# A change to a kernel

A Trainium2 kernel in raw Bass. Each change is traced through the code before it is run; then its result is given, and at the end why.

## The inputs

From the reference program:

~~~python
D_MODEL = 1024
BATCH = 1
SEQ = 512
DEPTH = 1
N_HEADS = 16
HEAD_DIM = 64
N_KV = 4
HPG = N_HEADS // N_KV
ATTN_DIM = N_HEADS * HEAD_DIM
KV_DIM = N_KV * HEAD_DIM
CMP_BLOCK = 32
CMP_STRIDE = 16
CMP_HIDDEN = 256
SEL_BLOCK = 64
N_SEL = 16
WINDOW = 512
Q_BLOCK = 128
FORCE_BONUS = 1e4
LRU_WIDTH = 1024
LRU_BLOCKS = 16
LRU_BW = LRU_WIDTH // LRU_BLOCKS
CONV_W = 4
LRU_C = 8.0
D_FF = -(-8 * D_MODEL // 768) * 256
IN_DIM = ATTN_DIM + 6 * KV_DIM + 3 * N_HEADS + 2 * LRU_WIDTH + 2 * D_MODEL
EPS = 1e-6
DEPTH_2 = 2
CHUNK = 64
QBLK = 128
POOL_WIDTH = D_MODEL
POOL_GROUPS = 4
POOL_GROUP = POOL_WIDTH // POOL_GROUPS
POOL_WINDOWS = (2, 4, 8, 16)
DIFF_QK_DIM = 128
DIFF_V_DIM = 2 * DIFF_QK_DIM
DIFF_HEADS = D_MODEL // DIFF_V_DIM
DIFF_QK_WIDTH = DIFF_HEADS * 2 * DIFF_QK_DIM
DIFF_V_WIDTH = DIFF_HEADS * DIFF_V_DIM
ROT_DIM = DIFF_QK_DIM // 4
ROPE_THETA = 500000.0
N_BRANCHES = 2
IN_WIDTH = POOL_WIDTH + 2 * DIFF_QK_WIDTH + DIFF_V_WIDTH + N_BRANCHES * D_MODEL
def setup_inputs(seed=0):
    out = dict(first_inputs(seed))
    for name, value in second_inputs(seed + 1).items():
        if name != "x":
            out[name + "_2"] = value
    return out
def setup_inputs(seed=0):
    import zlib
    import numpy as np
    out = dict(_drawn_inputs(seed))
    spreads = {}
    factors = {'norm1_g': 4.325,
     'q_norm_g': 8.0,
     'k_norm_g': 8.0,
     'cmp_pos_k': 8.0,
     'cmp_b1_k': 8.0,
     'cmp_b2_k': 21.795,
     'cmp_b1_v': 23.353,
     'cmp_b2_v': 8.0,
     'lru_ba': 8.0,
     'lru_bi': 8.0,
     'norm2_g': 3.099,
     'norm1_g_2': 2.991,
     'q_norm_g_2': 7.037,
     'k_norm_g_2': 6.734,
     'lam_k1_2': 3.096,
     'subln_g_2': 35.154,
     'pool_scale_2': 5.596,
     'norm2_g_2': 3.45}
    for name, (base, spread) in spreads.items():
        noise = np.random.default_rng([zlib.crc32(name.encode()), seed]).standard_normal(out[name].shape)
        drawn = base * np.exp(spread * noise) if base else spread * noise
        out[name] = __import__('jax').numpy.asarray(drawn.astype(out[name].dtype))
    for name, factor in factors.items():
        out[name] = (out[name] * factor).astype(out[name].dtype)
    return out
~~~

## The kernel

This version passes the check below. Parts that the changes do not touch are left out, as marked.

~~~python
from contextlib import ExitStack
import numpy as np
import concourse.bass as bass
from concourse import mybir
F32 = mybir.dt.float32
F32R = mybir.dt.float32r
ALU = mybir.AluOpType
ACT = mybir.ActivationFunctionType
AX = mybir.AxisListType
P = 128
T = 512
TT = T // P
D = 1024
KT = D // P
# ... lines 15 to 82 left out
    at = CONST["edge"].start
# ... lines 84 to 91 left out
class Steps:
    def __init__(self, sem, names):
        self.sem, self.names = sem, {x: i for i, x in enumerate(names)}
    def at(self, n, name=None):
        return n * len(self.names) + (len(self.names) if name is None else self.names[name] + 1)
# ... lines 97 to 108 left out
def build(nc, a, out):
    with ExitStack() as ctx:
# ... lines 111 to 159 left out
        qz = pl(2, 2, T, dt=F32R)
# ... lines 161 to 235 left out
        psA = pb("psA", 2, T)
        psS = pb("psS", 2, T)
# ... lines 238 to 277 left out
        qi_act = steps("query_hi", ["head0", "head1"])
        q_pe = steps("query_sums", ["sum"])
# ... lines 280 to 282 left out
        us_pe = steps("unit_scores", ["s0", "s1", "s2", "s3"])
        um_dve = steps("unit_maxima", ["max0", "max1", "max2", "max3", "neg"])
        ue_act = steps("unit_exps", ["e0", "e1", "e2", "e3"])
        ug_dve = steps("unit_gates", ["rec", "gate"])
        up_dve1 = steps("unit_probabilities", ["k0", "k1", "k2", "k3"])
        ut_pe = steps("unit_transposed", ["all"])
# ... lines 289 to 292 left out
        cm_dve = steps("compressed_maxima", ["add", "max", "sub"])
# ... lines 294 to 306 left out
        lr_dve = steps("lru_vector", ["tap0", "tap1", "tap2", "tap3", "lo", "w0", "w1", "one", "rec", "ratio",
                                      "ix", "b", "scan", "out", "out_lo"])
# ... lines 309 to 353 left out
        def _(sp):
            def load(c, s, parts, dst=None, settle=False):
# ... lines 356 to 360 left out
                for lo, hi, src in parts:
                    sp.dma_start(slot[:, lo:hi, :] if dst is None else dst(slot, lo), src).then_inc(wload[s], 16)
# ... lines 363 to 457 left out
        def _(pool):
# ... lines 459 to 474 left out
            def bias_of(n, hd, c=False):
                h = CONST["slope"].start + n + 8 * hd
                dst, name = (cbias, "cdist") if c else (bias, "dist")
                dist = con[:, CONST[name]]
                nc.gpsimd.tensor_tensor(dst[:, hd, :], dist, con[:, h:h + 1].broadcast_to(list(dist.shape)), ALU.mult).then_inc(b_pool.sem, 1)
            def query_lo(n):
                pool.wait_ge(b_pool.sem, b_pool.at(n, "head1" if n == 0 else "compressed1"))
                for hd in range(2):
                    rows = slice(hd * HD, (hd + 1) * HD)
                    pool.wait_ge(qi_act.sem, qi_act.at(n, f"head{hd}"))
                    nc.gpsimd.tensor_tensor(qz[rows, hd, 1, :], h_t[rows, :], hi_f(qz[rows, hd, 0, :]), ALU.subtract).then_inc(ql_pool.sem, 1)
                    pool.wait_ge(ql_pool.sem, ql_pool.at(n, f"lo{hd}"))
# ... lines 487 to 496 left out
            for n in range(8):
                if n < 6:
                    split_query(n + 2)
                if n < 7:
                    pool.wait_ge(um_dve.sem, um_dve.at(4 * n + 1, "max3"))
                    bias_of(n + 1, 0)
                    pool.wait_ge(cm_dve.sem, cm_dve.at(n, "add"))
                    bias_of(n + 1, 0, True)
                    bias_of(n + 1, 1, True)
                    query_lo(n + 1)
                    pool.wait_ge(um_dve.sem, um_dve.at(4 * n + 3, "max3"))
                    bias_of(n + 1, 1)
            with pool.Fori(C_LRU // RAW, C_ALL // RAW) as i:
                for s in range(RAW):
                    split(i * RAW + s, i, s)
        def tail_pe(pe, chunk, free, proj, norm, c0, t0, src, k, n, ff):
            with pe.Fori(0, 4) as i:
                for s in range(2):
                    proj(c0 + i * 2 + s, t0 + i * 2 + s, s, lambda h, kt: src[:, h, kt, :])
            norm(k, n + 7)
            with pe.Fori(0, FT) as i:
                for s in range(2):
                    proj(c0 + 8 + i * 2 + s, t0 + 8 + i * 2 + s, s)
            pe.wait_ge(ff_dve.sem, ff_dve.at(ff + FT - 1))
            settled(pe)
            c1, t1 = c0 + 8 + 2 * FT, t0 + 8 + 2 * FT
            with pe.Fori(0, 4) as i:
                for m in range(2):
                    free(t1 + i * 2 + m)
                    for q in range(3):
                        s = 3 * m + q
                        chunk(c1 + i * 6 + s, s, psA[:, m, :], lambda h, kt: hid[:, h, q * KT + kt, :],
                              min(KT, FT - q * KT), q == 0, q == 2)
            norm(k + 1, n + 15)
        def attention_pe(pe, free, three, compressed, compressed_norm):
            mm = nc.tensor.matmul
            def query(n, kts):
                if kts[0] == 0:
                    if n < 2:
                        pe.wait_ge(drained.sem, drained.at(T_CMP + n))
                    else:
                        free(T_Q + n)
                    if n:
                        pe.wait_ge(q_dve.sem, q_dve.at(n - 1, "newton"))
                    pe.wait_ge(wsplit.sem, wsplit.at(C_Q + n))
                for kt in kts:
                    i = three(psA[:, n % 2, :], lambda h: wsp[:, n % 2, h, kt, :], lambda h: xg[:, h, kt, :], kt == 0, kt == KT - 1, True)
                if kts[-1] == KT - 1:
# ... lines 545 to 550 stand in the diff
                if U % 4 == 0 and 0 in xs:
                    pe.wait_ge(ql_pool.sem, ql_pool.at(n))
                for x in xs:
# ... lines 554 to 561 stand in the diff
                    three(psS[:, x % 2, 0:w], lambda h: qz[:, hd, h, qt * P:(qt + 1) * P],
                          lambda h: kn[:, br, n // 4, h, 0:w], True, True).then_inc(us_pe.sem, 1)
            def transposes(U):
                if U:
                    pe.wait_ge(ul_dve.sem, ul_dve.at(U - 1))
                for qt in range(TT):
                    pe.wait_ge(up_dve1.sem, up_dve1.at(U, f"k{qt}"))
                    for kt in range(qt + 1):
                        to = PT_AT[kt] + (qt - kt) * P
                        i = nc.tensor.transpose(psT[:, to // T, to % T:to % T + P],
                                                Pm[:, U % 2, P_AT[qt] + kt * P:P_AT[qt] + (kt + 1) * P], ident)
                i.then_inc(ut_pe.sem, 1)
            def values(U):
                n, hd, br = U // 4, U % 4 // 2, U % 2
                if br == 0 and U:
                    pe.wait_ge(ol_dve.sem, ol_dve.at(U // 2 - 1))
                pe.wait_ge(ul_dve.sem, ul_dve.at(U))
                for kt in range(TT):
                    w = T - kt * P
                    i = three(psO[:, kt * P:T], lambda h: vtok[:, br, h, kt, n // 4 * P:(n // 4 + 1) * P],
                              lambda h: PT[:, h, PT_AT[kt]:PT_AT[kt] + w], br == 0 and kt == 0, False, True)
# ... lines 583 to 591 stand in the diff
                pe.wait_ge(cp_dve.sem, cp_dve.at(n))
                if n < 7:
                    pe.wait_ge(q_dve.sem, q_dve.at(n + 1, "newton"))
                for qt in range(TT):
                    i = nc.tensor.transpose(psA[0:HD, n % 2, qt * P:(qt + 1) * P],
                                            Pc[:, qt, :, :].rearrange("p h n -> p (h n)"), ident)
                i.then_inc(ct_pe.sem, 1)
            def c_values(n, hd):
                pe.wait_ge(cl_dve.sem, cl_dve.at(n))
                three(psO[:, :], lambda h: vc[:, h, n // 4, :], lambda h: PTc[h][:, :], False, True, True).then_inc(cv_pe.sem, 1)
            x4 = range(4)
            query(0, range(KT))
            pe.wait_ge(drained.sem, drained.at(T_CMP + 1))
            query_sums(0)
            compressed()
            query(1, range(KT))
            pe.wait_ge(kv_dve.sem, kv_dve.at(0, "v"))
            scores(0, (0, 1))
            compressed_norm()
            scores(0, (2, 3))
# ... lines 612 to 644 stand in the diff
            def chunk(c, s, dst, rhs, kts=KT, first=True, last=True):
                pe.wait_ge(wsplit.sem, wsplit.at(c))
                w = wsp[:, s % SPLIT]
                for kt in range(kts):
                    for n, (wh, xh) in enumerate(((0, 0), (0, 1), (1, 0))):
                        i = mm(dst, w[:, wh, kt, :], rhs(xh, kt), start=first and kt == 0 and n == 0,
                               stop=last and kt == kts - 1 and n == 2)
                i.then_inc(used.sem, 1)
            def free(t):
                pe.wait_ge(drained.sem, drained.at(t - 2))
            def rhs_x(h, kt):
                return xg[:, h, kt, :]
            def proj(c, t, s, rhs=rhs_x):
                free(t)
                chunk(c, s, psA[:, s % 2, :], rhs)
            def three(dst, lh, rh, start=False, stop=False, skip=False):
                for n, (x, y) in enumerate(((0, 0), (0, 1), (1, 0))):
                    i = mm(dst, lh(x), rh(y), start=start and n == 0, stop=stop and n == 2, skip_group_check=skip)
                return i
            def norm(k, n):
                pe.wait_ge(res_dve.sem, res_dve.at(n))
                mm(psO[:, :], ones, acc[:, :], start=True, stop=True).then_inc(nm_pe.sem, 1)
            def headnorm(n, sums, w=T):
                pe.wait_ge(hn_act.sem, hn_act.at(n, "square"))
                mm(psO[:, 0:w], sums, h_sq[:, 0:w], start=True, stop=True).then_inc(hn_pe.sem, 1)
            def headnorm2(n, x):
                if x:
                    pe.wait_ge(h2_dve.sem, h2_dve.at(n * 4 + (x - 1), "newton"))
                pe.wait_ge(h2_act.sem, h2_act.at(n * 4 + x, "square"))
                mm(psO[:, :], ones, sq[:, x % 2, :], start=True, stop=True).then_inc(h2_pe.sem, 1)
            def values2(n, x):
                pe.wait_ge(v2_raw.sem, v2_raw.at(n * 2 + x))
                for t in range(TT):
                    i = nc.tensor.transpose(psT[:, x, t * P:(t + 1) * P], raw2[:, 4 + x, t * P:(t + 1) * P], ident)
                i.then_inc(v2_pe.sem, 1)
            def scores2(n):
                pe.wait_ge(h2_lo.sem, h2_lo.at(n * 4 + 3))
                for c in range(2):
                    for x, qt in enumerate((3, 2, 1, 0)):
                        if c or x >= 2:
                            pe.wait_ge(a2_dve.sem, a2_dve.at(n, f"max{c}_{x - 2}" if x >= 2 else f"max0_{x + 2}"))
                        three(psS[:, x % 2, 0:P * (qt + 1)], lambda h: qk2[:, c, h, qt * P:(qt + 1) * P],
# ... lines 687 to 696 left out
            def products2(n):
                pe.wait_ge(a2_dve.sem, a2_dve.at(n, "lo"))
                for d in range(2):
                    for kt in range(TT):
                        w = T - kt * P
                        i = three(psS[:, d, kt * P:T], lambda h: vtok2[:, h, kt, d * P:(d + 1) * P],
# ... lines 703 to 711 left out
            for f in range(KT):
# ... lines 713 to 716 left out
                for t in range(TT):
                    i = nc.tensor.transpose(psA[:, f % 2, t * P:(t + 1) * P], xin[:, t, f * P:(f + 1) * P], ident)
# ... lines 719 to 725 left out
            nc.tensor.transpose(psS[:, 1, 0:PAR_N], prow[0:PAR_N, :], con[0:PAR_N, 0:PAR_N]).then_inc(su_pe.sem, 1)
            nc.tensor.transpose(psS[:, 1, 256:256 + 2 * PAR2_N], prow2[0:2 * PAR2_N, :],
                                con[0:2 * PAR2_N, 0:2 * PAR2_N]).then_inc(su_pe.sem, 1)
            pe.wait_ge(cg_dve.sem, cg_dve.at(0, "gw_lo"))
            for kt in range(KT):
                i = three(psS[0:48, 0, :], lambda h: gw[:, h, kt, :], lambda h: xg[:, h, kt, :], kt == 0, kt == KT - 1)
# ... lines 732 to 749 left out
            for kv, bank in enumerate((psA, psS)):
                for s in range(4):
# ... lines 752 to 754 left out
                    chunk(C_CMP + 4 * kv + s, s, bank[:, m, 0:160].rearrange("p (g n) -> p g n", n=32),
                          lambda h, kt: E[:, kv, h, :, half * KT + kt:half * KT + kt + 249:8],
                          first=half == 0, last=half == 1)
# ... lines 758 to 765 left out
            def compressed():
                pe.wait_ge(drained.sem, drained.at(T_CMP + 3))
                for kt in range(2):
                    i = three(psS[:, 0, 0:P], lambda h: w2[:, 0, h, kt, :], lambda h: hidr[:, 0, h, kt, :], kt == 0, kt == 1)
                for g in range(GROUPS):
                    for kt in range(2):
                        i = three(psS[0:32, 1, 256 + g * HD:256 + (g + 1) * HD],
# ... lines 773 to 778 left out
            attention_pe(pe, free, three, compressed, compressed_norm)
            pe.wait_ge(lw_dve.sem, lw_dve.at(0))
            with pe.Fori(0, KT) as m:
# ... lines 782 to 785 left out
                for w in range(2):
                    three(psS[:, w, :], lambda h: bd[:, h, w, :], lambda h: xcr[:, h, :], True, True).then_inc(lr_pe.sem, 1)
# ... lines 788 to 796 left out
            with pe.Fori(0, LAYERS) as l:
# ... lines 798 to 840 left out
                for g in range(4):
                    c, t = c0 + (L_PW + g), t0 + (U_PW + 2 * g)
                    pe.wait_ge(wsplit.sem, wsplit.at(c))
                    for m in range(2):
                        free(t + m)
                        for k in range(2):
                            i = three(psA[:, m, :], lambda x: wsp[:, g % SPLIT, x, 2 * k + m, :],
# ... lines 848 to 862 left out
        def _(dve):
# ... lines 864 to 869 left out
            def drain(c, t, s, dst):
                dve.wait_ge(used.sem, used.at(c))
                v.scalar_tensor_tensor(dst, psA[:, s % 2, :], -0.5, c_rs[:, :], ALU.mult, ALU.mult).then_inc(drained.sem, 1)
            def flat(b):
                return b[:, :, :, :].rearrange("p h k t -> p h (k t)")
            def residual(n, m, s, gain, add, c=None):
                x = xT[:, :, :].rearrange("p k t -> p (k t)")[:, bass.ds(m * T, T)]
                g2 = flat(xg)
                if add:
                    dve.wait_ge(used.sem, used.at(c))
                    v.tensor_tensor(x, x, psA[:, s, :], ALU.add).then_inc(drained.sem, 1)
# ... lines 881 to 883 left out
                if not add and n:
                    dve.wait_ge(res_dve.sem, res_dve.at(n - 1))
                dve.wait_ge(res_act.sem, res_act.at(n, "square"))
                v.tensor_tensor(acc[:, :], acc[:, :], sq[:, s, :], ALU.add).then_inc(res_dve.sem, 1)
            def norm(k):
                dve.wait_ge(nm_act.sem, nm_act.at(k))
                v.scalar_tensor_tensor(n_b[:, :], psO[:, :], D * EPS, n_r2[:, :], ALU.add, ALU.mult).then_inc(nm_dve.sem, 1)
# ... lines 891 to 895 left out
            def headnorm(n, src, gain, dst_lo, dst_hi, dim, w=T):
                dve.wait_ge(hn_act.sem, hn_act.at(n, "root2"))
                v.scalar_tensor_tensor(n_b[:, 0:w], psO[:, 0:w], dim * EPS, n_r2[:, 0:w], ALU.add, ALU.mult).then_inc(hn_dve.sem, 1)
# ... lines 899 to 906 left out
            def setup_copy(f):
                dve.wait_ge(su_pe.sem, 2 + f)
                v.tensor_copy(xT[:, f, :], psA[:, f % 2, :]).then_inc(drained.sem, 1)
# ... lines 910 to 945 left out
            link(v.tensor_copy(par[:, KT:], psS[:, 1, KT:PAR_N]))
            link(v.tensor_copy(par2[:, 0:2 * PAR2_N], psS[:, 1, 256:256 + 2 * PAR2_N]))
# ... lines 948 to 953 left out
            v.scalar_tensor_tensor(gsc[0:48, :], psS[0:48, 0, :], -0.5, c_rs[0:48, :], ALU.mult, ALU.mult).then_inc(cg_dve.sem, 1)
# ... lines 955 to 969 left out
            for n in range(4):
                kv, m = n // 2, n % 2
                dve.wait_ge(used.sem, used.at(C_CMP + 2 * n + 1))
                bank = (psA, psS)[kv]
                v.tensor_tensor(bcol[:, n:n + 1], bank[:, m, P:P + 1], pcol("b1v" if kv else "b1k", m), ALU.add).then_inc(ch_dve.sem, 1)
                dve.wait_ge(ch_act.sem, ch_act.at(n))
                v.tensor_tensor(hidr[:, kv, 1, m], hidc[:, m, :], hi_f(hidr[:, kv, 0, m]), ALU.subtract).then_inc(drained.sem, 1)
            def query(n):
                drain(C_Q + n, T_Q + n, n, qraw[:, :])
            def query_norm(n):
                dve.wait_ge(qr_act.sem, qr_act.at(n))
                v.scalar_tensor_tensor(n_b[:, :], psA[:, (n + 1) % 2, :], HD * EPS, n_r2[:, :], ALU.add, ALU.mult).then_inc(q_dve.sem, 1)
                dve.wait_ge(q_dve.sem, q_dve.at(n, "newton"))
                v.scalar_tensor_tensor(n_b[:, :], n_b[:, :], 3.0, n_r0[:, :], ALU.subtract, ALU.mult).then_inc(q_dve.sem, 1)
                dve.wait_ge(q_dve.sem, q_dve.at(n, "scale"))
                if n:
                    dve.wait_ge(ql_pool.sem, ql_pool.at(n - 1))
                v.scalar_tensor_tensor(h_t[:, :], qraw[:, :], pcol("qg"), n_b[:, :], ALU.mult, ALU.mult).then_inc(q_dve.sem, 1)
            def maxima(U, xs):
                n, hd, o = U // 4, U % 4 // 2, 32 * (U % 2)
                dve.wait_ge(b_pool.sem, b_pool.at(n, f"head{hd}"))
                for x in xs:
                    qt = TT - 1 - x
                    w = P * (qt + 1)
                    dve.wait_ge(us_pe.sem, us_pe.at(U, f"s{x}"))
                    v.tensor_tensor_reduce(out=Pm[:, U % 2, P_AT[qt]:P_AT[qt] + w], in0=bias[:, hd, T - w:T],
                                           in1=psS[:, x % 2, 0:w], scale=1.0, scalar=-3e38, op0=ALU.add,
                                           op1=ALU.max, accum_out=st[:, o + qt:o + qt + 1]).then_inc(um_dve.sem, 1)
                if 3 in xs:
                    dve.wait_ge(um_dve.sem, um_dve.at(U, "max3"))
                    v.tensor_scalar(st[:, o + 4:o + 8], st[:, o:o + 4], -HD ** -0.5, None, ALU.mult).then_inc(um_dve.sem, 1)
            def probabilities(U):
                n, hd, br, o = U // 4, U % 4 // 2, U % 2, 32 * (U % 2)
                dve.wait_ge(ue_act.sem, ue_act.at(U))
                v.reciprocal(st[:, o + 12:o + 16], st[:, o + 8:o + 12]).then_inc(ug_dve.sem, 1)
                dve.wait_ge(ug_dve.sem, ug_dve.at(U, "rec"))
                g = 3 * (n + 8 * hd) + 1 + br
                v.tensor_tensor(st[:, o + 16:o + 20].unsqueeze(2), st[:, o + 12:o + 16].unsqueeze(2), gates[:, :, g:g + 1],
                                ALU.mult).then_inc(ug_dve.sem, 1)
                dve.wait_ge(ug_dve.sem, ug_dve.at(U))
                for qt in range(TT):
                    pq = Pm[:, U % 2, P_AT[qt]:P_AT[qt] + P * (qt + 1)]
                    v.tensor_scalar(pq, pq, st[:, o + 16 + qt:o + 17 + qt], None, ALU.mult).then_inc(up_dve1.sem, 1)
            def lo(U):
                dve.wait_ge(uh_act.sem, uh_act.at(U))
                v.tensor_tensor(PT[:, 1, :], psT[:, :, :].rearrange("p b t -> p (b t)")[:, 0:1280], hi_f(PT[:, 0, :]),
                                ALU.subtract).then_inc(ul_dve.sem, 1)
            pcq = Pc[:, :, :, :].rearrange("p q h n -> p h q n")
            def per_row(o):
                return cst[:, o:o + 8].rearrange("p (h q o) -> p h q o", h=2, o=1).broadcast_to([P, 2, TT, 32])
# ... lines 1020 to 1026 stand in the diff
                dve.wait_ge(cm_dve.sem, cm_dve.at(n, "max"))
                v.tensor_tensor(pcq, pcq, per_row(0), ALU.subtract).then_inc(cm_dve.sem, 1)
            def c_probabilities(n):
                def step(i, name):
                    i.then_inc(cp_dve.sem, 1)
                    dve.wait_ge(cp_dve.sem, cp_dve.at(n, name))
                dve.wait_ge(ce_act.sem, ce_act.at(n))
                mask = con[:, CONST["cmask"]].rearrange("p (q n) -> p q n", n=32).unsqueeze(1).broadcast_to([P, 2, TT, 32])
                step(v.tensor_tensor(pcq, pcq, mask, ALU.mult), "mask")
                step(v.tensor_reduce(cst[:, 8:16].rearrange("p (h q) -> p h q", h=2), pcq, AX.X, ALU.add), "sum")
                step(v.tensor_scalar(cst[:, 16:24], cst[:, 8:16], 1e-30, None, ALU.max), "guard")
                step(v.reciprocal(cst[:, 24:32], cst[:, 16:24]), "rec")
                gt = gates[:, :, :].rearrange("p q (h m r) -> p h q m r", h=2, r=3)[:, :, :, n, 0:1]
                step(v.tensor_tensor(cst[:, 32:40].rearrange("p (h q o) -> p h q o", h=2, o=1),
                                     cst[:, 24:32].rearrange("p (h q o) -> p h q o", h=2, o=1), gt, ALU.mult), "gate")
                v.tensor_tensor(pcq, pcq, per_row(32), ALU.mult).then_inc(cp_dve.sem, 1)
            def c_lo(n):
                dve.wait_ge(ch_act2.sem, ch_act2.at(n))
                v.tensor_tensor(PTc[1][0:HD, :], psA[0:HD, n % 2, :], hi_f(PTc[0][0:HD, :]), ALU.subtract).then_inc(cl_dve.sem, 1)
            def out_lo(n, hd):
# ... lines 1047 to 1060 stand in the diff
                v.memset(qz[HD - hd * HD:P - hd * HD, hd, :, :].bitcast(F32), 0.0).then_inc(pad_dve.sem, 1)
                v.memset(PTc[hd][HD:P, :].bitcast(F32), 0.0).then_inc(pad_dve.sem, 1)
            query(0)
            query_norm(0)
            dve.wait_ge(kv_pe.sem, 1)
            v.tensor_scalar(kcraw[:, :], psS[:, 0, 0:P], pcol("b2k"), None, ALU.add).then_inc(kv_dve.sem, 1)
            v.tensor_tensor(vcraw[0:32], psS[0:32, 1, 256:512].rearrange("p (g d) -> p g d", d=HD),
                            b2v[0:32, :].unsqueeze(1).broadcast_to([32, GROUPS, HD]), ALU.add).then_inc(kv_dve.sem, 1)
            dve.wait_ge(kv_dve.sem, kv_dve.at(0, "v"))
            dve.wait_ge(pad_dve.sem, pad_dve.at(0, "vc"))
            def diagonal(h, b):
                return vc[32 * b:32 * b + 32, h, :, b * HD:(b + 1) * HD]
            for b in range(2):
                v.tensor_copy(diagonal(0, b), vcraw[0:32, b::2, :]).then_inc(kv_dve.sem, 1)
            for b in range(2):
                dve.wait_ge(kv_dve.sem, kv_dve.at(0, f"v_hi{b}"))
                if b:
                    v.tensor_copy(vcraw2[32:64], vcraw[0:32]).then_inc(kv_dve.sem, 1)
                    dve.wait_ge(kv_dve.sem, kv_dve.at(0, "v_moved"))
                src = (vcraw, vcraw2)[b][32 * b:32 * b + 32, b::2, :]
                v.tensor_tensor(diagonal(1, b), src, hi_f(diagonal(0, b)), ALU.subtract).then_inc(kv_dve.sem, 1)
            query(1)
            dve.wait_ge(ql_pool.sem, ql_pool.at(0))
# ... lines 1084 to 1103 stand in the diff
            dve.wait_ge(cv_pe.sem, cv_pe.at(15))
            link(v.memset(acc[:, :], 0.0))
            lam = par[:, PAR["lam"]]
            z, f1, f2, f3 = (small[:, 16 + 8 * j:24 + 8 * j] for j in range(4))
            v.scalar_tensor_tensor(z, lam, -1.0, lam, ALU.mult, ALU.max).then_inc(sp_dve.sem, 1)
            dve.wait_ge(sp_act.sem, 1)
            link(v.tensor_scalar(f1, z, 2.0, None, ALU.add))
            link(v.reciprocal(f2, f1))
            link(v.tensor_tensor(f1, z, f2, ALU.mult))
            link(v.tensor_tensor(f2, f1, f1, ALU.mult))
            link(v.tensor_scalar(f3, f2, 1.0 / 19, None, ALU.mult))
            for odd in (17, 15, 13, 11, 9, 7, 5, 3):
                link(v.scalar_tensor_tensor(f3, f3, 1.0 / odd, f2, ALU.add, ALU.mult))
            link(v.scalar_tensor_tensor(f3, f3, 1.0, f1, ALU.add, ALU.mult))
            link(v.tensor_scalar(f1, lam, -8.0, 0.0, ALU.mult, ALU.max))
            link(v.scalar_tensor_tensor(small[:, 0:8], f3, 16.0, f1, ALU.mult, ALU.add))
            link(v.tensor_scalar(small[:, 8:16], small[:, 0:8], -1.0, None, ALU.mult))
            v.memset(bd[:, :, :, :].bitcast(F32), 0.0).then_inc(lw_dve.sem, 1)
            v.memset(lx[:, 0:3], 0.0).then_inc(lw_dve.sem, 1)
            dve.wait_ge(lw_dve.sem, lw_dve.at(0))
            dve.wait_ge(lw_in, 32)
            def col(name, i):
                return par[:, bass.ds(i + PAR[name].start, 1)]
            r_, i_, t_, a_, u_ = lt
            s_, o_ = t_, i_
            with dve.Fori(0, KT) as m:
                def step(i):
                    i.then_inc(lr_dve.sem, 1)
                def own(name):
                    dve.wait_ge(lr_dve.sem, lr_dve.at(m, name))
                def act(name):
                    dve.wait_ge(lr_act.sem, lr_act.at(m, name))
                c, t = C_LRU + m * 4, T_LRU + m * 4
                drain(c, t, 0, lx[:, 3:T + 3])
                dve.wait_ge(drained.sem, drained.at(t))
                step(v.tensor_scalar(xc[:, :], lx[:, 3:T + 3], col("cw", m + 3 * KT), col("cb", m), ALU.mult, ALU.add))
                for k in range(3):
                    own(f"tap{k}")
                    step(v.scalar_tensor_tensor(xc[:, :], lx[:, 2 - k:T + 2 - k], col("cw", m + (2 - k) * KT), xc[:, :],
                                                ALU.mult, ALU.add))
                drain(c + 1, t + 1, 1, gl[:, :])
# ... lines 1145 to 1153 left out
                step(v.tensor_scalar(u_[:, :], t_[:, :], 1.0, None, ALU.add))
# ... lines 1155 to 1160 left out
                v.tensor_tensor(mixT[:, :, :].rearrange("p k t -> p (k t)")[:, bass.ds(m * T, T)], mg[:, :], psA[:, 1, :],
# ... lines 1162 to 1166 left out
                step(v.tensor_tensor_scan(o_[:, :], a_[:, :], u_[:, :], 0.0, ALU.mult, ALU.add))
# ... lines 1168 to 1172 left out
                own("out_lo")
            mrgf, mixf = flat(attnT), mixT[:, :, :].rearrange("p k t -> p (k t)")
            with dve.Fori(0, KT) as m:
# ... lines 1176 to 1180 left out
                v.tensor_tensor(gl[:, :], mg[:, :], psA[:, 1, :], ALU.mult).then_inc(drained.sem, 1)
                dve.wait_ge(drained.sem, drained.at(t + 1))
                v.tensor_tensor(xc[:, :], gl[:, :], mixf[:, at], ALU.add).then_inc(mx_dve.sem, 1)
# ... lines 1184 to 1212 left out
            def rotated2(n, x):
# ... lines 1214 to 1222 left out
                v.tensor_tensor(raw2[r32, x, :], raw2[r32, x, :], rot[r32, :], ALU.add).then_inc(h2_rot.sem, 1)
            def headnorm2(n, x):
                c = n * 4 + x
                dve.wait_ge(h2_root.sem, h2_root.at(c, "root2"))
                v.scalar_tensor_tensor(n_b[:, :], psO[:, :], QK2 * EPS, n_r2[:, :], ALU.add, ALU.mult).then_inc(h2_dve.sem, 1)
# ... lines 1228 to 1240 left out
            def softmax2(n):
# ... lines 1242 to 1245 left out
                for c in range(2):
                    o = 32 * c
                    for x, qt in enumerate((3, 2, 1, 0)):
# ... lines 1249 to 1251 left out
                        step(v.tensor_tensor_reduce(out=Pm2[:, c, P_AT[qt]:P_AT[qt] + w], in0=con2[:, CON2["chunk"]][:, T - w:T],
                                                    in1=psS[:, x % 2, 0:w], scale=1.0, scalar=-3.3e38, op0=ALU.add, op1=ALU.max,
# ... lines 1254 to 1265 left out
                for qt in range(TT):
                    at = slice(P_AT[qt], P_AT[qt] + P * (qt + 1))
                    own(f"scale{qt}")
                    step(v.scalar_tensor_tensor(Pm2[:, 0, at], Pm2[:, 1, at], st2[:, 48 + qt:49 + qt], Pm2[:, 0, at], ALU.mult, ALU.add))
# ... lines 1270 to 1273 left out
            def out2(n, h):
                dve.wait_ge(a2_act.sem, a2_act.at(n, "root2"))
                v.scalar_tensor_tensor(n_b[:, :], psT[:, 2, :], V2 * EPS, n_r2[:, :], ALU.add, ALU.mult).then_inc(a2_dve.sem, 1)
# ... lines 1277 to 1284 left out
            with dve.Fori(0, LAYERS) as l:
# ... lines 1286 to 1351 left out
                def pool2(m):
# ... lines 1353 to 1358 left out
                    for k in range(g + 1):
                        dst, b = (ya, yb)[k % 2], 1 << k
                        lo = 2 * b - 1
                        upool(v.tensor_tensor(dst[:, lo:T + 16], src[:, lo:T + 16], src[:, lo - b:T + 16 - b], ALU.add))
# ... lines 1363 to 1381 left out
                for m in range(KT):
                    dve.wait_ge(used.sem, used.at(c0 + (L_PW + m // 2)))
                    v.tensor_scalar(poolT[:, m, :], psA[:, m % 2, :], layer_col("ps", m), None, ALU.mult).then_inc(drained.sem, 1)
# ... lines 1385 to 1387 left out
                with dve.Fori(0, KT) as m:
# ... lines 1389 to 1396 left out
                    v.tensor_tensor(mt2[:, :], mg2[:, 0, :], mg2[:, 1, :], ALU.add).then_inc(m2_dve.sem, 1)
# ... lines 1398 to 1404 left out
        def _(act):
# ... lines 1406 to 1467 left out
            for n in range(4):
                kv, m = n // 2, n % 2
                act.wait_ge(ch_dve.sem, n + 1)
                bank = (psA, psS)[kv]
                ac(hidc[:, m, :], bank[:, m, 0:P], ACT.Gelu_apprx_tanh, bias=bcol[:, n:n + 1]).then_inc(ch_act.sem, 1)
                act.wait_ge(ch_act.sem, ch_act.at(n, "gelu"))
                ac(hidr[:, kv, 0, m], hidc[:, m, :], ACT.Copy).then_inc(ch_act.sem, 1)
            logexp()
            def query_square(n):
                act.wait_ge(drained.sem, drained.at(T_Q + n))
                ac(h_sq[:, :], qraw[:, :], ACT.Square).then_inc(qs_act.sem, 1)
            def query_roots(n):
                act.wait_ge(q_pe.sem, q_pe.at(n))
                roots(psA[:, (n + 1) % 2, :], HD, qr_act, n)
            def query_hi(n):
                act.wait_ge(q_dve.sem, q_dve.at(n, "apply"))
                for hd in range(2):
                    rows = slice(hd * HD, (hd + 1) * HD)
                    ac(qz[rows, hd, 0, :], h_t[rows, :], ACT.Copy).then_inc(qi_act.sem, 1)
            def exps(U):
                o = 32 * (U % 2)
                act.wait_ge(um_dve.sem, um_dve.at(U))
                for qt in range(TT):
                    pq = Pm[:, U % 2, P_AT[qt]:P_AT[qt] + P * (qt + 1)]
                    ac(pq, pq, ACT.Exp, bias=st[:, o + 4 + qt:o + 5 + qt], scale=HD ** -0.5,
                       accum_out=st[:, o + 8 + qt:o + 9 + qt]).then_inc(ue_act.sem, 1)
            def hi(U):
                act.wait_ge(ut_pe.sem, ut_pe.at(U))
                if U:
                    act.wait_ge(uv_pe.sem, uv_pe.at(U - 1))
                ac(PT[:, 0, :], psT[:, :, :].rearrange("p b t -> p (b t)")[:, 0:1280], ACT.Copy).then_inc(uh_act.sem, 1)
            def c_exps(n):
                act.wait_ge(cm_dve.sem, cm_dve.at(n))
                pcf = Pc[:, :, :, :].rearrange("p q h n -> p (q h n)")
                ac(pcf, pcf, ACT.Exp, scale=HD ** -0.5).then_inc(ce_act.sem, 1)
            def c_hi(n):
                act.wait_ge(ct_pe.sem, ct_pe.at(n))
                ac(PTc[0][0:HD, :], psA[0:HD, n % 2, :], ACT.Copy).then_inc(ch_act2.sem, 1)
            def out_hi(n, hd):
                rows = slice(hd * HD, (hd + 1) * HD)
                act.wait_ge(cv_pe.sem, cv_pe.at(2 * n + hd))
                ac(attnT[rows, 0, n, :], psO[rows, :], ACT.Copy).then_inc(oh_act.sem, 1)
            query_square(0)
            query_roots(0)
            query_hi(0)
            act.wait_ge(kv_dve.sem, kv_dve.at(0, "k"))
            headnorm(4, kcraw[:, :], kc[:, 0], HD, P)
# ... lines 1515 to 1538 stand in the diff
                if n < 6:
                    query_square(n + 2)
            out_hi(7, 1)
            act.wait_ge(ol_dve.sem, ol_dve.at(15))
            for w, name in enumerate(("lru_wa", "lru_wi")):
                act.dma_start(lruw[:, w, :, :], a[name][0].rearrange("(m b) k j -> (b k) m j", b=2)).then_inc(lw_in, 16)
            z = small[:, 16:24]
            act.wait_ge(sp_dve.sem, 1)
            ac(z, z, ACT.Exp, scale=-1.0).then_inc(sp_act.sem, 1)
            act.wait_ge(lw_in, 32)
            act.wait_ge(lw_dve.sem, lw_dve.at(0))
            def col(name, i):
                return par[:, bass.ds(i + PAR[name].start, 1)]
            r_, i_, t_, a_, u_ = lt
            s_, o_ = t_, i_
            with act.Fori(0, KT) as m:
                def step(i):
                    i.then_inc(lr_act.sem, 1)
                def own(name):
                    act.wait_ge(lr_act.sem, lr_act.at(m, name))
                def dve(name):
                    act.wait_ge(lr_dve.sem, lr_dve.at(m, name))
                dve("tap3")
                step(ac(xcr[:, 0], xc[:, :], ACT.Copy))
                for b in range(2):
                    rw = slice(b * HD, (b + 1) * HD)
                    raw = lruw[:, :, :, :].rearrange("p w m j -> p w (m j)")[rw, :, bass.ds(m * HD, HD)]
                    step(ac(bd[rw, 0, :, rw], raw, ACT.Copy))
                act.wait_ge(drained.sem, drained.at(T_LRU + m * 4 + 1))
                step(ac(gl[:, :], gl[:, :], ACT.Gelu_apprx_tanh))
                act.wait_ge(drained.sem, drained.at(T_LRU + m * 4 + 2))
                step(ac(mg[:, :], mg[:, :], ACT.Sigmoid))
                act.wait_ge(lr_pe.sem, lr_pe.at(m))
                step(ac(r_[:, :], psS[:, 0, :], ACT.Sigmoid, bias=col("ba", m)))
                step(ac(i_[:, :], psS[:, 1, :], ACT.Sigmoid, bias=col("bi", m)))
                own("r")
                step(ac(t_[:, :], r_[:, :], ACT.Tanh, scale=small[:, bass.ds(m, 1)]))
                step(ac(a_[:, :], r_[:, :], ACT.Exp, scale=small[:, bass.ds(m + 8, 1)]))
                dve("ratio")
                step(ac(s_[:, :], u_[:, :], ACT.Sqrt, scale=2.0))
                dve("out")
                step(ac(flat(lruT)[:, 0, bass.ds(m * T, T)], u_[:, :], ACT.Copy))
# ... lines 1581 to 1633 left out
            def outsquares2(n):
                act.wait_ge(a2_pe.sem, a2_pe.at(n, "v"))
                for d in range(2):
                    ac(os2[:, d, :], psS[:, d, :], ACT.Copy).then_inc(a2_act.sem, 1)
                    ac(Pm2[:, 1, d * T:(d + 1) * T], psS[:, d, :], ACT.Square).then_inc(a2_act.sem, 1)
# ... lines 1639 to 1704 left out
def kernel(**inputs):
# ... lines 1706 to 1710 left out
    args = {name: nc.dram_tensor(f"in_{name}", x.shape, F32, kind="ExternalInput").ap() for name, x in arrays.items()}
    out = nc.dram_tensor("result", (1, T, D), F32, kind="ExternalOutput").ap()
    build(nc, args, out)
    ran = run_bass_kernel_spmd(nc, [{f"in_{name}": x for name, x in arrays.items()}], core_ids=[0])
    return ran.results[0]["result"]
~~~

## The check

Each version is built for the chip and then run in the instruction-level simulator with its race detector on. The run must end, and the outputs must be finite and agree with the reference within bounds. A version can fail by a data race, a semaphore race, a deadlock, NaN or inf, wrong values, a read of memory that it has not written, or a refusal by the build. The simulator fills memory that was never written with NaN and refuses most reads of bytes that still belong to an earlier tile.

## Change 1, to the kernel above

~~~diff
--- before.py
+++ after.py
@@ -545,6 +545,8 @@
                     i.then_inc(used.sem, 1)
             def query_sums(n):
                 pe.wait_ge(qs_act.sem, qs_act.at(n))
+                if n:
+                    pe.wait_ge(cm_dve.sem, cm_dve.at(n - 1, "add"))
                 mm(psA[:, (n + 1) % 2, :], blk, h_sq[:, :], start=True, stop=True).then_inc(q_pe.sem, 1)
             def scores(U, xs):
                 n, hd, br = U // 4, U % 4 // 2, U % 2
@@ -554,8 +556,6 @@
                     qt = TT - 1 - x
                     if x >= 2:
                         pe.wait_ge(um_dve.sem, um_dve.at(U, f"max{x - 2}"))
-                    elif U % 4 == 2 or U == 1:
-                        pe.wait_ge(cm_dve.sem, cm_dve.at(n, "add")) if U > 1 else pe.wait_ge(um_dve.sem, um_dve.at(0, f"max{x + 2}"))
                     elif U:
                         pe.wait_ge(um_dve.sem, um_dve.at(U - 1, f"max{x + 2}"))
                     w = P * (qt + 1)
@@ -583,9 +583,9 @@
                 i.then_inc(uv_pe.sem, 1)
             def c_scores(n):
                 for hd in range(2):
-                    pe.wait_ge(um_dve.sem, um_dve.at(4 * n + 1, f"max{hd + 2}"))
                     for qt in range(TT):
-                        i = three(psS[:, hd, qt * 32:qt * 32 + 32], lambda h: qz[:, hd, h, qt * P:(qt + 1) * P],
+                        at = hd * P + qt * 32
+                        i = three(psA[:, n % 2, at:at + 32], lambda h: qz[:, hd, h, qt * P:(qt + 1) * P],
                                   lambda h: kc[:, h, 32 * (2 * (n // 4) + hd):32 * (2 * (n // 4) + hd) + 32], True, True)
                 i.then_inc(cs_pe.sem, 1)
             def c_transposes(n):
@@ -612,33 +612,23 @@
             scores(1, x4)
             pe.wait_ge(hn_dve.sem, hn_dve.at(4))
             c_scores(0)
+            def unit(U, *beside):
+                if U + 2 < 32:
+                    scores(U + 2, (0, 1))
+                transposes(U)
+                if U + 2 < 32:
+                    scores(U + 2, (2, 3))
+                for f, *args in beside:
+                    f(*args)
+                values(U)
             for n in range(8):
-                U, last = 4 * n, n == 7
-                transposes(U)
-                scores(U + 2, x4)
-                if not last:
-                    query_sums(n + 1)
-                values(U)
-                transposes(U + 1)
-                scores(U + 3, x4)
-                c_transposes(n)
-                values(U + 1)
+                U, last, ahead = 4 * n, n == 7, n < 6
+                unit(U, *[(query_sums, n + 1)] * (not last))
+                unit(U + 1, (c_transposes, n))
                 c_values(n, 0)
-                transposes(U + 2)
-                if not last:
-                    scores(U + 4, x4)
-                if n < 6:
-                    query(n + 2, range(4))
-                values(U + 2)
-                transposes(U + 3)
-                if not last:
-                    scores(U + 5, x4)
-                if n < 6:
-                    query(n + 2, range(4, KT))
-                values(U + 3)
+                unit(U + 2, *[(c_scores, n + 1)] * (not last), *[(query, n + 2, range(3))] * ahead)
+                unit(U + 3, *[(query, n + 2, range(3, KT))] * ahead)
                 c_values(n, 1)
-                if not last:
-                    c_scores(n + 1)
         @block.tensor
         def _(pe):
             mm = nc.tensor.matmul
@@ -1020,7 +1010,7 @@
             def c_maxima(n):
                 dve.wait_ge(b_pool.sem, b_pool.at(n, "compressed1"))
                 dve.wait_ge(cs_pe.sem, cs_pe.at(n))
-                v.tensor_tensor(pcq, psS[:, :, 0:P].rearrange("p h (q n) -> p h q n", n=32),
+                v.tensor_tensor(pcq, psA[:, n % 2, 0:2 * P].rearrange("p (h q n) -> p h q n", h=2, n=32),
                                 cbias[:, :, :].rearrange("p h (q n) -> p h q n", n=32), ALU.add).then_inc(cm_dve.sem, 1)
                 dve.wait_ge(cm_dve.sem, cm_dve.at(n, "add"))
                 v.tensor_reduce(cst[:, 0:8].rearrange("p (h q) -> p h q", h=2), pcq, AX.X, ALU.max).then_inc(cm_dve.sem, 1)
@@ -1047,14 +1037,14 @@
                 rows = slice(hd * HD, (hd + 1) * HD)
                 dve.wait_ge(oh_act.sem, oh_act.at(2 * n + hd))
                 v.tensor_tensor(attnT[rows, 1, n, :], psO[rows, :], hi_f(attnT[rows, 0, n, :]), ALU.subtract).then_inc(ol_dve.sem, 1)
-            def unit(U, extra=None):
+            def unit(U, out=None):
                 if U + 2 < 32:
                     maxima(U + 2, (0, 1))
                 if U + 1 < 32:
                     probabilities(U + 1)
+                if out is not None:
+                    out_lo(*out)
                 lo(U)
-                if extra is not None:
-                    c_lo(extra)
                 if U + 2 < 32:
                     maxima(U + 2, (2, 3))
             for hd in range(2):
@@ -1084,20 +1074,22 @@
             headnorm(4, kcraw[:, :], pcol("kg", 0), kc[:, 1], kc[:, 0], HD, P)
             maxima(0, range(4))
             maxima(1, range(4))
+            c_maxima(0)
             probabilities(0)
+            c_probabilities(0)
             for n in range(8):
                 U, last = 4 * n, n == 7
-                if n:
-                    out_lo(n - 1, 1)
-                c_maxima(n)
-                unit(U)
+                unit(U, (n - 1, 1) if n else None)
                 if not last:
                     query_norm(n + 1)
-                c_probabilities(n)
-                unit(U + 1, n)
-                out_lo(n, 0)
-                unit(U + 2)
+                unit(U + 1)
+                c_lo(n)
+                unit(U + 2, (n, 0))
+                if not last:
+                    c_maxima(n + 1)
                 unit(U + 3)
+                if not last:
+                    c_probabilities(n + 1)
                 if n < 6:
                     query(n + 2)
             out_lo(7, 1)
@@ -1515,24 +1507,26 @@
             query_square(1)
             exps(0)
             exps(1)
+            c_exps(0)
             for n in range(8):
                 U, last = 4 * n, n == 7
                 if n:
                     out_hi(n - 1, 1)
                 hi(U)
-                c_exps(n)
                 if not last:
                     query_roots(n + 1)
                 exps(U + 2)
                 hi(U + 1)
                 c_hi(n)
+                if not last:
+                    act.wait_ge(us_pe.sem, us_pe.at(U + 3))
+                    query_hi(n + 1)
                 exps(U + 3)
-                if not last:
-                    query_hi(n + 1)
                 out_hi(n, 0)
                 hi(U + 2)
                 if not last:
                     exps(U + 4)
+                    c_exps(n + 1)
                 hi(U + 3)
                 if not last:
                     exps(U + 5)
~~~

### Trace

1. The diff, hunk by hunk.
- `query_sums`: adds `pe.wait_ge(cm_dve.sem, cm_dve.at(n - 1, "add"))` before the write of `psA[:, (n + 1) % 2]`.
- `scores`: drops the special wait; every x < 2 with U > 0 now waits for `um_dve.at(U - 1, max{x+2})`. Bank `psS[x % 2]`.
- `c_scores`: the output moves from `psS[:, hd]` to `psA[:, n % 2, hd*128 + qt*32]`; its `um_dve` wait goes.
- PE loop: new `unit(U, *beside)` runs scores(U+2, (0,1)), transposes(U), scores(U+2, (2,3)), the extras, values(U). `c_scores(n+1)` and the two query pieces (kt 0-2, 3-7) move.
- `c_maxima`: reads `psA[:, n % 2, 0:256]`.
- DVE `unit`: `out_lo` goes before `lo(U)`; `c_lo` leaves.
- DVE loop: c_maxima and c_probabilities run one head ahead.
- ACT loop: c_exps one head ahead; `query_hi(n+1)` precedes `exps(U+3)` behind `us_pe.at(U + 3)`.

2. psA banks. For n=0: query(0) fills bank 0 and is drained. `query_sums(0)` waits for `qs_act.at(0)`, and `query_square(0)` waits for `drained.at(T_Q + 0)`, so c_scores(0) into bank 0 comes after the drain. `query_sums(1)` then writes bank 0 behind `cm_dve.at(0, "add")`=1, which is the only PSUM read of c_scores(0). c_transposes(0) writes bank 0 behind `q_dve.at(1, "newton")` and `cp_dve.at(0)`. query(2) writes bank 0 after c_values(0,0), which waited for `cl_dve.at(0)`. Middle, n=3: c_scores(4) writes bank 0; query(4) was drained before `query_sums(4)`, and c_transposes(2) in bank 0 was read before `cl_dve.at(2)`. query(5) goes to bank 1, so it does not meet c_maxima(4). Last: c_scores(7) in bank 1 is issued in loop 6 after query_sums(7); c_transposes(7) waits for `cp_dve.at(7)`, behind the add. The banks hold. The new 256 columns fit in one 512-column bank, and each three-matmul group closes before the next starts, so the clearing of the whole bank's bits by a start flag costs nothing here (the Trainium skill's PSUM page).

3. psS without c_scores. scores(2, x=0) waits for `um_dve.at(1, "max2")`, the last reader of bank 0; x=1 waits for "max3"; x=2,3 wait for that unit's own max0, max1. scores(1) keeps its old wait through the general branch. Closed by the `elif U:` line.

4. qz. query_hi(1) overwrites `qz[.., 0, :]`. On PE, the readers of head 0 are scores(0..3) and c_scores(0). `us_pe.at(3)` covers scores(3), and c_scores(0) is earlier on PE, where matmuls complete in program order. query_lo(1) follows qi_act. c_scores(1) follows scores(4), which waits for `ql_pool.at(1)`. Ordered.

5. Pm has two slots, `Pm[:, U % 2, ...]`, so unit U+2 takes unit U's slot. Who reads unit U last? `transposes(U)` on PE: `Pm[:, U % 2, P_AT[qt] + kt * P:...]` for qt 0..3, after `up_dve1.at(U, k{qt})`. Who writes it next? `maxima(U + 2, (0, 1))` on DVE, with `out=Pm[:, U % 2, P_AT[qt]:P_AT[qt] + w]` for qt=3 and qt=2.
 Its waits are `b_pool.at(n, head{hd})` and `us_pe.at(U, s{x})` for U+2. In the old PE order, transposes(U) came before scores(U+2), so s0 of U+2 implied that the transposes had completed. In the new `unit`, scores(U+2, (0, 1)) is issued before transposes(U).

6. By hand, n=0, U=0. DVE: maxima(0), maxima(1), c_maxima(0), probabilities(0), c_probabilities(0), then maxima(2, (0,1)). x=0 waits for `us_pe.at(2, "s0")` = 2*4+1 = 9 and writes Pm slot 0, qt=3, 512 columns. PE: scores(2, (0,1)) raises us_pe to 9 and 10, and only then transposes(0), which reads slot 0, qt=3, raises ut_pe to 1. Does another DVE wait carry ut_pe(0)? c_probabilities(0) waits for `ce_act.at(0)`; c_exps(0) follows exps(1) on ACT and waits for cm_dve only. hi(0), the first ACT instruction behind `ut_pe.at(0)`, is later, and DVE learns of it only at `lo(0)`, after maxima(2, (0,1)) and probabilities(1). b_pool head1 of n=0 comes from Pool's setup; query_lo(0) waits for it and scores(0) waits for query_lo(0), so it precedes the attention transposes. Nothing orders the pair.

7. Middle trip, U=13. maxima(15, (0,1)) waits for s0, s1 of unit 15, issued before transposes(13). The last DVE knowledge is `uh_act.at(12)` through lo(12), which gives ut_pe(12) only. Same hole. Here the transposes wait for `ul_dve.at(12)` and probabilities that DVE issued earlier, so the PE reads and the DVE write can truly overlap. Last: U=29 with maxima(31) is the same. maxima(U+2, (2,3)) is safe: it follows lo(U), hence ut_pe(U).

8. Could `st` be hit likewise? maxima(U+2) writes `st[o:o+4]`; exps(U) read o+4.. and finished before probabilities(U) by `ue_act.at(U)`. The "neg" write comes after that too. Closed.

9. Pc and PTc. c_maxima(n+1) writes Pc after c_lo(n), which waits for c_hi(n), which waits for `ct_pe.at(n)`. c_hi(n+1) waits for `ct_pe.at(n+1)`, after c_values(n,1). Ordered.

10. Deadlock. query_hi(n+1) needs scores(U+3) complete, which need max0/max1 of U+3 from DVE unit(U+1), before lo(U+1); hi(U+1) and c_hi(n) are ahead of it on ACT and need transposes, values(U) and c_transposes that PE reaches. out_lo(n,0) needs out_hi after c_values(n,0), and values(U+2) needs that out_lo; PE reaches c_values first. out_lo(n-1,1) in unit(U) needs c_values(n-1,1), already issued. c_maxima(n+1) needs c_scores(n+1), placed before values(U+2); DVE has passed lo(U+2) by then. Pool gets `cm_dve.at(n, "add")` earlier than before. No cycle found. The waits in split_query are left out.

11. Weighing. The psA move is well guarded. The overwrite of `Pm[:, U % 2]` at qt=3 and 2 by maxima(U+2, (0,1)), against the read by transposes(U), is ordered by nothing on any trip, and U=0 is the first. A race detector should report it whatever the timing; wrong values would only be its consequence. Forecast: a data race on Pm.

Verdict before the run: it fails with a data race (chance of passing: 4 in 100).

### Result

The version failed with a data race.

~~~text
RaceCondition: Single-core race (core 0)
WRITE(b26_74) without proper synchronization with prior op READ(b26_74) which is PE instruction #705, but this WRITE is only synchronized with PE instructions through #695.
Prior Instruction I-2782 :  PE Matmult wait:S[unit_probabilities]>=4 out=[dt.float32@psT_set+384:[[1536, 128], [1, 128]]] in=[dt.float32@b5_53_set:[[1204, 128], [1, 128]], dt.float32@b26_74_set+768:[[2560, 128], [1, 128]]] start_tensor_calc=True stop_tensor_calc=True is_transpose=True tile_size=(128, 128) tile_position=(0, 0) 
Current Instruction I-7251 : DVE TENSOR_TENSOR_REDUCE_ADD_MAX wait:S[unit_scores]>=9 out=[dt.float32@b26_74_set+768:[[2560, 128], [1, 512]], dt.float32@b29_77_set+3:[[64, 128], [1, 1]]] in=[dt.float32@b24_72_set+512:[[1024, 128], [1, 512]], dt.float32@psS_set:[[1024, 128], [1, 512]], -300000000000000000000000000000000000000, 1] isa_opcode=174 verify=True op_name=TENSOR_TENSOR_REDUCE_ADD_MAX rd1_en=True subdim=0 shape=CustomDveShape.TTSS imm2=0.0 row=1 perf_max=0 stateful=False 
~~~

## Trying a fix

Steps 5 to 7 found this fault. PE #705 is the qt=3, kt=0 transpose of unit 0, reading Pm at +768; #695 closes s0 of unit 2, unit_scores 9, with three s1 matmuls and six transposes between. The DVE write is maxima(2, (0, 1)). It needs the count of ut_pe for unit U - 2.

~~~diff
--- before.py
+++ after.py
@@ -978,4 +978,6 @@
             def maxima(U, xs):
                 n, hd, o = U // 4, U % 4 // 2, 32 * (U % 2)
+                if U > 1:
+                    dve.wait_ge(ut_pe.sem, ut_pe.at(U - 2))
                 dve.wait_ge(b_pool.sem, b_pool.at(n, f"head{hd}"))
                 for x in xs:
~~~

Every maxima from unit 2 on now follows the last transpose that reads its Pm slot, in both parities. No cycle appears: transposes(U) needs scores(U + 2, (0, 1)), probabilities(U) and lo(U - 1), none of which needs maxima(U + 2). The early scores keep their place. Tiles and counts stay as they were. The remaining risk is a second race behind the first, in the moved compressed work or in left-out lines; the printed waits appear to cover it. Chance of passing: 88 in 100.

The patched version passed the check.

The pass confirms, in the simulator with its race detector, that this wait is enough; the patched version was not run on a chip. It cures the fault and keeps the early scores. What it gives up is the overlap of `maxima(U + 2, (0, 1))`, and of `probabilities(U + 1)` and any `out_lo` queued behind it, with `transposes(U)`. At the `(2, 3)` calls it adds nothing, since `lo(U)` already covers them. The wait could also stand in DVE's `unit`, before the first `maxima`.

## Why change 1 failed

The rule comes from the code and the message: rewriting a slot that another engine reads needs a wait that covers its last reader. Before the change, PE issued `transposes(U)` ahead of `scores(U + 2, x4)`. Matmuls complete in program order, so the wait on the new scores carried the finished reads as well.

A chip is exposed too: the Trainium skill's architecture page says engines run in parallel with only semaphores between them, so new scores could replace probabilities being transposed. Whether they overlap in time is not run.

The trace in hindsight. The forecast was right. Step 5 decided it, by asking who reads unit U's slot last once the PE order had changed. Step 6 then gave the exact pair and ruled out ACT, Pool and `lo(0)` as hidden carriers of ut_pe. The detector confirms the U=0 pair; step 7's trips at U=13 and U=29 were not reached by the failing run, but the code shows the same missing wait. The patched version's pass supports steps 2, 3, 4, 8, 9 and 10 in the simulator, since it keeps the psA move, the single psS wait and the early `query_hi`. Step 10 rested in part on the left-out `split_query` lines, which it said. No second fault showed.

To carry over. When a reorder issues the producer of a slot's next contents ahead of the slot's last reader, check that the overwriting engine still has a wait that covers that reader, directly or through a chain such as the one behind `lo(U)`; a wait on the producer covered the reader only through the old program order.
